# A change to a kernel

A Trainium2 kernel in raw Bass. Each change is traced through the code before it is run; then its result is given, and at the end why.

## The inputs

From the reference program:

~~~python
D_MODEL = 1024
BATCH = 1
SEQ = 256
DEPTH = 2
HEAD_DIM = 64
QBLOCK = 128
ROPE_THETA = 10000.0
PLE_DIM = 256
LN_EPS = 1e-5
RMS_EPS = 1e-6
NEG = -1e30
BIG = 1e30
A_HEADS = 8
IDX_HEADS = 8
IDX_DIM = 64
DSA_TOPK_MAX = 256
B_HEADS = 8
CMP_LEN = 32
CMP_STRIDE = 16
SEL_LEN = 32
SEL_BLOCKS_MAX = 8
WINDOW = 512
C_HEADS = 16
FORGET_BIAS_INIT = 3.0
N_EXPERTS = 64
TOP_K = 8
N_GROUPS = 8
TOPK_GROUPS = 4
D_EXPERT = 256
ROUTED_SCALE = 2.5
EXPERT_BLOCK = 256
N_EVEN = (DEPTH + 1) // 2
N_ODD = DEPTH // 2
ALPHA = (2.0 * DEPTH) ** 0.25
BETA = (8.0 * DEPTH) ** -0.25
MIX_A = A_HEADS * HEAD_DIM
MIX_B = B_HEADS * HEAD_DIM
MIX_EVEN = MIX_A + MIX_B
MIX_ODD = C_HEADS * HEAD_DIM
EVEN_SPLITS = (MIX_A, HEAD_DIM, HEAD_DIM, IDX_HEADS * IDX_DIM, IDX_DIM, IDX_HEADS, MIX_B, 6 * HEAD_DIM, 3 * B_HEADS)
EVEN_COLS = sum(EVEN_SPLITS)
ODD_SPLITS = (MIX_ODD, MIX_ODD, MIX_ODD, C_HEADS)
ODD_COLS = sum(ODD_SPLITS)
kernel_name = 'hybrid_dsa_nsa_fox_moe_trunk'
~~~

The reference program's inputs, by name, type and shape:

~~~text
x: float32 [1, 256, 1024]
p: float32 [2, 1, 256, 256]
ev_w_in: float32 [1, 1024, 2144]
ev_b_gate: float32 [1, 24]
ev_cmp_pos_k: float32 [1, 32, 64]
ev_cmp_w1_k: float32 [1, 2048, 64]
ev_cmp_w2_k: float32 [1, 64, 64]
ev_cmp_pos_v: float32 [1, 32, 64]
ev_cmp_w1_v: float32 [1, 2048, 64]
ev_cmp_w2_v: float32 [1, 64, 64]
ev_w_o: float32 [1, 1024, 1024]
od_w_in: float32 [1, 1024, 3088]
od_b_f: float32 [1, 16]
od_w_o: float32 [1, 1024, 1024]
ln1_g: float32 [2, 1024]
ln1_b: float32 [2, 1024]
ln2_g: float32 [2, 1024]
ln2_b: float32 [2, 1024]
router_w: float32 [2, 1024, 64]
router_bias: float32 [2, 64]
exp_w1: float32 [2, 64, 1024, 256]
exp_w3: float32 [2, 64, 1024, 256]
exp_w2: float32 [2, 64, 256, 1024]
sh_w1: float32 [2, 1024, 256]
sh_w3: float32 [2, 1024, 256]
sh_w2: float32 [2, 256, 1024]
ple_w_gate: float32 [2, 1024, 1024]
ple_w_proj: float32 [2, 256, 1024]
ple_norm_g: float32 [2, 1024]
~~~

## The kernel

This version passes the check below. Parts that the changes do not touch are left out, as marked.

~~~python
from contextlib import ExitStack
import numpy as np
import concourse.bass as bass
from concourse import mybir
ALU = mybir.AluOpType
ACT = mybir.ActivationFunctionType
F32 = mybir.dt.float32
AX_X = mybir.AxisListType.X
P = 128
D = 1024
DC = D // P
SEQ = 256
NT = SEQ // P
DEPTH = 2
HD = 64
# ... lines 16 to 18 left out
NEG = -1e30
TAKEN = -3e38
ALPHA = (2.0 * DEPTH) ** 0.25
SCALE = HD ** -0.5
HEADS = 8
FOX_HEADS = 16
IDX_SCALE = (8 * 64) ** -0.5
TOPK_KEYS = 64
CMP_LEN = 32
CMP_STRIDE = 16
N_CMP = (SEQ - CMP_LEN) // CMP_STRIDE + 1
CMP_PAD = 16
# ... lines 31 to 36 left out
QA, KA, VA, QI, KI, WI, QB, KC, VC, KS, VS, KW, VW, GB = (
    0, 512, 576, 640, 1152, 1216, 1224, 1736, 1800, 1864, 1928, 1992, 2056, 2120)
EVEN_COLS = 2144
# ... lines 40 to 44 left out
PIECE = 512
UNROLL = 4
C_ID = 0
C_CAUSAL = C_ID + P
C_TRI = C_CAUSAL + SEQ
C_COS = C_TRI + 2 * SEQ
C_SIN = C_COS + NT * 32
C_CCOS = C_SIN + NT * 32
C_CSIN = C_CCOS + 32
C_CBIAS = C_CSIN + 32
C_CVALID = C_CBIAS + NT * CMP_PAD
C_REP = C_CVALID + NT * CMP_PAD
C_BD = C_REP + P
# ... lines 58 to 65 stand in the diff
    t[:, C_ID:C_ID + P] = np.eye(P)
    t[:, C_CAUSAL + P:C_CAUSAL + SEQ] = np.where(r[None, :] > r[:, None], NEG, 0.0)
    for c in range(NT):
        tok, pos = c * P + r, np.arange(SEQ)
# ... lines 70 to 74 left out
    for c in range(NT):
# ... lines 76 to 79 left out
        t[:, C_CBIAS + CMP_PAD * c:C_CBIAS + CMP_PAD * (c + 1)] = np.where(ok, 0.0, NEG)
        t[:, C_CVALID + CMP_PAD * c:C_CVALID + CMP_PAD * (c + 1)] = ok
    t[:N_CMP, C_CCOS:C_CCOS + 32] = cos[last]
    t[:N_CMP, C_CSIN:C_CSIN + 32] = sin[last]
# ... lines 84 to 90 stand in the diff
    t[:, C_IOTA:C_IOTA + SLOTS] = np.arange(SLOTS)
    return t
def build_trunk(nc, a, out):
    with ExitStack() as ctx:
        def sb(name, *shape):
            return ctx.enter_context(nc.sbuf_tensor(name, [P, *shape], F32))
        sems = {}
        def sem(name):
            if name not in sems:
                sems[name] = ctx.enter_context(nc.semaphore(name))
            return sems[name]
        ps = ctx.enter_context(nc.psum_tensor("ps", [P, 8, 512], F32))
        ring = sb("ring", RING, SLOT)
        const = sb("const", C_END)
        x_tok = sb("x_tok", NT, D)
        xT = sb("xT", DC, SEQ)
        proj = sb("proj", NT, EVEN_COLS)
        qkT = sb("qkT", 17, SEQ)
        roped = sb("roped", NT, 2048)
        pT = sb("pT", 2, 1024)
        o_tok = sb("o_tok", NT, D)
        gb_row = sb("gb_row", 2, D)
# ... lines 113 to 117 left out
        small = sb("small", 1024)
        stats = sb("stats", NT, 2, 6)
        selbias = sb("selbias", NT, SEQ)
# ... lines 121 to 123 left out
        scores = roped[:, :, :].rearrange("p t n -> p (t n)").rearrange("p (u n) -> p u n", u=4)
        cmp_w1 = o_tok[:, :, :].rearrange("p t n -> p (t n)").rearrange("p (l f) -> p l f", l=CMP_LEN)
# ... lines 126 to 133 stand in the diff
        logf = small[:, 64:64 + NT * FOX_HEADS].rearrange("p (t n) -> p t n", t=NT)
        aug_k = small[:, 256:512]
        proj_flat = proj[:, :, :].rearrange("p t n -> p (t n)")
        aug_q = proj_flat[:, NT * D:NT * D + 8 * SEQ].rearrange("p (h n) -> p h n", h=8)
        aug_d = small[:, 512:768]
# ... lines 139 to 146 left out
        chosen = roped[:, 1, 0:128].rearrange("p (t n) -> p t n", t=NT)
        place = roped[:, 1, 128:256].rearrange("p (t n) -> p t n", t=NT)
        gates_over = roped[:, 1, 256:384].rearrange("p (t n) -> p t n", t=NT)
# ... lines 150 to 156 stand in the diff
        coef_h = rows[:, 32:40]
# ... lines 158 to 160 left out
        best8 = rows[:, 48:56]
# ... lines 162 to 164 left out
        gate_sig = rows[:, 136:184]
        cmp_m = rows[:, 184:200]
# ... lines 167 to 170 left out
        peT = rows[:, 456:488]
# ... lines 172 to 179 stand in the diff
        def static_item(parts, release):
            items.append((parts, release))
        def piece(w, c0, c1):
# ... lines 183 to 189 stand in the diff
        shared_item = {}
        for L in range(DEPTH):
# ... lines 192 to 218 left out
        for k, (parts, _) in enumerate(items):
# ... lines 220 to 224 left out
        def wait_item(eng, k):
            eng.wait_ge(w_loaded[k % RING], loaded[k])
        UP_N = DC * FE
        DOWN0 = 2 * UP_N
        def ffn_views(slot):
            w1 = ring[:, slot, 0:UP_N].rearrange("p (c f) -> p c f", c=DC)
# ... lines 231 to 236 stand in the diff
            def up_load(slot, w1, w3):
# ... lines 238 to 251 left out
            sp.dma_start(const[:, :], a["const"]).then_inc(sem("const_loaded"), 16)
# ... lines 253 to 294 left out
        def _(pool):
            pool.memset(small[:, 0:1024], 0.0).then_inc(sem("small_zero"), 1)
            pool.dma_start(bgate[:, :], a["ev_b_gate"][0].partition_broadcast(P)).then_inc(sem("bias_loaded"), 16)
            pool.dma_start(fox_b[:, :], a["od_b_f"][0].partition_broadcast(P)).then_inc(sem("bias_loaded"), 16)
            pe_t = qkT[:, 16, 0:2 * HD]
            pool.dma_start(pe_t[0:CMP_LEN, 0:HD], a["ev_cmp_pos_k"][0]).then_inc(sem("cmp_loaded"), 16)
            pool.dma_start(pe_t[0:CMP_LEN, HD:2 * HD], a["ev_cmp_pos_v"][0]).then_inc(sem("cmp_loaded"), 16)
            pool.dma_start(cmp_w1[0:HD], a["ev_cmp_w1_k"][0].rearrange("(l d) f -> d l f", d=HD)).then_inc(sem("cmp_loaded"), 16)
            pool.dma_start(cmp_w1[HD:P], a["ev_cmp_w1_v"][0].rearrange("(l d) f -> d l f", d=HD)).then_inc(sem("cmp_loaded"), 16)
# ... lines 304 to 310 stand in the diff
                    pool.wait_ge(sem(f"pT_tp{L - 1}"), NT)
# ... lines 312 to 325 stand in the diff
                 1: [("fox", t, g) for t in range(NT) for g in range(4)]}
        BRANCH = {"sel": (20, 28, VS), "win": (20, 30, VW), "dsa": (0, 8, VA)}
        def n_keys(t):
            return (t + 1) * P
# ... lines 330 to 332 left out
        def _(pe):
# ... lines 334 to 342 left out
                pe.wait_ge(sem("xT_dve"), NT * (j + 1))
# ... lines 344 to 349 stand in the diff
                        if u >= 2:
                            pe.wait_ge(sem(f"sc_biased{L}"), u - 1)
                        for s, h in enumerate(unit_slots(g)):
# ... lines 353 to 359 stand in the diff
                                                start=False, stop=True)
                            else:
                                q0, k0, _ = BRANCH[what]
# ... lines 363 to 394 left out
            pe.wait_ge(sem("const_loaded"), 16)
            for L in range(DEPTH):
# ... lines 397 to 402 left out
                transpose_x(3 * L, x_tok, ready)
# ... lines 404 to 410 stand in the diff
                        for t in range(NT):
                            if j >= 2:
                                pe.wait_ge(sem(f"proj_t{t}_{L}"), j - 1)
                            for c in range(DC):
# ... lines 415 to 471 stand in the diff
                        if n >= 4:
# ... lines 473 to 480 stand in the diff
                    w = slot_view(k, FOX_HEADS, DC)
                    for t in range(NT):
# ... lines 483 to 485 left out
                        ins.then_inc(sem(f"proj_mm{L}"), 1)
# ... lines 487 to 697 left out
        def _(act):
            def copy_T(name, count):
                for t in range(NT):
                    act.wait_ge(sem("xT_tp"), count + t + 1)
                    act.activation(xT[:, 0:4, t * P:(t + 1) * P],
                                   ps[:, 2 * t, :].rearrange("p (c n) -> p c n", c=4),
                                   ACT.Copy).then_inc(sem(name), 1)
            def attention(L):
                units = UNITS[L % 2]
                for u in range(len(units) + 1):
                    if u < len(units):
                        what, t, g = units[u]
                        K = n_keys(t)
                        act.wait_ge(sem(f"sc_max{L}"), u + 1)
                        for s, h in enumerate(unit_slots(g)):
                            ins = act.activation(scores[:, u % 2, s * K:(s + 1) * K], scores[:, u % 2, s * K:(s + 1) * K],
# ... lines 714 to 719 stand in the diff
                        act.wait_ge(sem(f"pT_tp{L}u"), v + 1)
# ... lines 721 to 723 left out
                        act.activation(pT[:, v % 2, 0:n], ps[:, 4:6, :].rearrange("p b n -> p (b n)")[:, 0:n],
                                       ACT.Copy).then_inc(sem(f"pT_copied{L}"), 1)
# ... lines 726 to 733 left out
            for L in range(DEPTH):
# ... lines 735 to 776 stand in the diff
                    act.wait_ge(sem("fox_abs"), 1)
# ... lines 778 to 780 left out
                    for j in range(4):
                        act.wait_ge(sem(f"proj_mm{L}"), NT + 2 * j + 1)
                        act.activation(qkT[:, 4 * j:4 * j + 2, :], ps[:, 2 * j % 4, :], ACT.Copy)\
                           .then_inc(sem(f"proj_t0_{L}"), 1)
                    for j in range(2):
                        act.wait_ge(sem(f"proj_mm{L}"), NT + 8 + 2 * j + 1)
# ... lines 787 to 876 left out
        def _(dve):
            step = [0]
            rs_count = [0]
            chain = sem("dve_step")
            def seq(ins):
                step[0] += 1
                ins.then_inc(chain, 1)
                dve.wait_ge(chain, step[0])
            def copy_T(name, count):
                for t in range(NT):
                    dve.wait_ge(sem("xT_tp"), count + t + 1)
# ... lines 888 to 905 stand in the diff
# ... lines 906 to 920 left out
                    if u >= 2 and u % 2 == 1:
# ... lines 922 to 927 left out
                        if what in ("sel", "win"):
                            br = 1 if what == "sel" else 2
                            gate = gate_sig.rearrange("p (t h b) -> p t h b", t=NT, b=3)[:, t, :, br]
# ... lines 931 to 942 left out
                        else:
                            c0 = 0 if what == "dsa" else 512 * (g // 2)
# ... lines 945 to 957 left out
            def layer_norm(L, which, other):
                j = 3 * L + which - 1
                for t in range(NT):
# ... lines 961 to 969 left out
                    dve.wait_ge(sem("gb_loaded"), 32 * (j + 1))
# ... lines 971 to 973 left out
                    dve.engine_nop().then_inc(sem("gb_used"), 1)
            tp = 0
            dve.wait_ge(sem("const_loaded"), 16)
            for L in range(DEPTH):
# ... lines 978 to 1085 stand in the diff
                    z = fox_zb
                    dve.tensor_tensor(z.rearrange("p (t n) -> p t n", t=NT), ps[:, 6, 0:NT * FOX_HEADS].rearrange("p (t n) -> p t n", t=NT),
                                          fox_b[:, :].unsqueeze(1).to_broadcast([P, NT, FOX_HEADS]), ALU.add)\
# ... lines 1089 to 1092 left out
                    dve.tensor_tensor(logf.rearrange("p t n -> p (t n)"), z, fox_t, ALU.subtract).then_inc(sem("logf"), 1)
# ... lines 1094 to 1152 left out
                dve.tensor_reduce(over_row, place, mybir.AxisListType.XY, ALU.max).then_inc(sem("place_max"), 1)
# ... lines 1154 to 1192 left out
                dve.wait_ge(sem("place_all"), L + 1)
# ... lines 1194 to 1226 left out
                    dve.wait_ge(sem("gb_loaded"), 32 * (3 * L + 3))
                    seq(dve.scalar_tensor_tensor(y_acc[:, t, :], ps[:, 4 + 2 * t:6 + 2 * t, :].rearrange("p b n -> p (b n)"),
                                                 rstd, gb_row[:, 0, :], ALU.mult, ALU.mult))
                    dve.engine_nop().then_inc(sem("gb_used"), 1)
# ... lines 1231 to 1254 left out
~~~

## The check

Each version is built for the chip and then run in the instruction-level simulator with its race detector on. The run must end, and the outputs must be finite and agree with the reference within bounds. A version can fail by a data race, a semaphore race, a deadlock, NaN or inf, wrong values, a read of memory that it has not written, or a refusal by the build. The simulator fills memory that was never written with NaN and refuses most reads of bytes that still belong to an earlier tile. The race detector takes semaphore waits and drains, with what follows from them, as order. Queue order serves between TensorE's matmuls and transposes, except in the row-tile case below; on another engine it does not order a compute instruction's write after an earlier compute instruction's read, whatever the distance. It also counts as data races, when nothing orders them, two engines on one PSUM bank and 32-partition quadrant, reads included; two matmuls from different row tiles of one tiling mode into one bank and quadrant; and two Pool instructions in which different Q7 cores both read or both write the same 16 partitions, the cores being counted from each operand's start partition. A wait on an engine's compute instruction covers its earlier compute instructions. Most reads of SBUF or PSUM bytes last written under another tensor's name are refused, padding included.

## Change 1, to the kernel above

~~~diff
--- before.py
+++ after.py
@@ -58,8 +58,6 @@
 C_DELTA = C_BD + HEADS
 C_IOTA = C_DELTA + FOX_HEADS // 2
 C_END = C_IOTA + SLOTS
-def slot_head(s):
-    return 2 * (s % 4) + s // 4
 def constant_table():
     t = np.zeros((P, C_END), np.float32)
     r = np.arange(P)
@@ -84,7 +82,7 @@
     for c in range(CMP_PAD):
         t[c, C_REP + c:C_REP + P:CMP_PAD] = 1.0
     for s in range(HEADS):
-        t[s * CMP_PAD:(s + 1) * CMP_PAD, C_BD + slot_head(s)] = 1.0
+        t[s * CMP_PAD:(s + 1) * CMP_PAD, C_BD + s] = 1.0
     for h in range(FOX_HEADS):
         t[64 * (h % 2) + h, C_DELTA + h // 2] = 1.0
         t[64 * (h % 2) + 32 + h, C_DELTA + h // 2] = -1.0
@@ -126,8 +124,11 @@
         h_silu_all = roped[:, 0, 0:512]
         h_all = roped[:, 0, 512:1024]
         y_acc = o_tok
-        cmp_blk = selbias[:, :, :].rearrange("p t n -> p (t n)")[:, 0:CMP_LEN * N_CMP].rearrange("p (l c) -> p l c", l=CMP_LEN)
+        tmp_o = sb("tmp_o", 512)[:, :]
+        cmp_blk = tmp_o[:, 0:CMP_LEN * N_CMP].rearrange("p (l n) -> p l n", l=CMP_LEN)
+        rope_tmp = sb("rope_tmp", SEQ)
         cmp_s = small[:, 512:768].rearrange("p (t n) -> p t n", t=NT)
+        cmp_all = cmp_s.rearrange("p t (s c) -> p (t s) c", s=8)
         small_pT = small[:, 768:1024].rearrange("p (t n) -> p t n", t=NT)
         v_bd = pT[:, 0, 0:512]
         v_fox = proj[:, :, :].rearrange("p t n -> p (t n)")[:, 0:NT * D].rearrange("p (t n) -> p t n", t=NT)
@@ -150,7 +151,7 @@
         over_row = rows[:, 490:491]
         over_all = rows[:, 491:492]
         ple_pT = pT[:, 0, 0:512].rearrange("p (c n) -> p c n", c=2)
-        relu_buf = pT[:, 1, 0:512].rearrange("p (b n) -> p b n", b=2)
+        relu_buf = pT[:, :, :].rearrange("p a n -> p (a n)").rearrange("p (b n) -> p b n", b=8)
         neg_max = rows[:, 0:8].rearrange("p (u s) -> p u s", u=2)
         denom = rows[:, 8:24].rearrange("p (u s) -> p u s", u=2)
         coef = rows[:, 24:32]
@@ -172,8 +173,6 @@
         var_eps = rows[:, 488:489]
         newton = rows[:, 489:490]
         kvT = small[:, 512:768]
-        tmp_o = sb("tmp_o", 512)[:, :]
-        o_tok_tmp = tmp_o
         ident = const[:, C_ID:C_ID + P]
         block = ctx.enter_context(nc.Block())
         items = []
@@ -183,7 +182,7 @@
             n = c1 - c0
             return ((0, DC * n), (DC, n), w.rearrange("(p c) n -> p c n", c=DC)[:, :, c0:c1])
         proj_pieces = {
-            0: [(c, min(c + PIECE, EVEN_COLS)) for c in range(0, EVEN_COLS, PIECE)],
+            0: [(512, 1024), (1024, 1536), (0, 512), (1536, 2048), (2048, EVEN_COLS)],
             1: [(3 * D, ODD_COLS)] + [(c, c + PIECE) for c in range(0, 3 * D, PIECE)],
         }
         first_item = {}
@@ -231,6 +230,21 @@
             w3 = ring[:, slot, UP_N:2 * UP_N].rearrange("p (c f) -> p c f", c=DC)
             w2 = ring[:, slot, DOWN0:DOWN0 + 2 * D].rearrange("p (c n) -> p c n", c=2)
             return w1, w3, w2
+        QKT_BATCHES = [((5, 6, 7, 8), 0), ((9,), 2), ((0, 1, 2, 3), 0), ((4,), 2), ((10, 11, 12, 13), 0), ((14, 15), 2)]
+        def rope_views(t, src, n, dst):
+            return (proj[:, t, src:src + n * HD].rearrange("p (n h k) -> p n h k", n=n, h=2),
+                    roped[:, t, dst * HD:(dst + n) * HD].rearrange("p (n h k) -> p n h k", n=n, h=2),
+                    const[:, C_COS + 32 * t:C_COS + 32 * t + 32], const[:, C_SIN + 32 * t:C_SIN + 32 * t + 32])
+        def rope(eng, step, src, dst, cs, sn, tmp, rows_=P):
+            n = src.shape[1]
+            c = cs.unsqueeze(1).unsqueeze(1)
+            s = sn.unsqueeze(1).to_broadcast([rows_, n, 32])
+            tmp = tmp[0:rows_, 0:n * 32].rearrange("p (n k) -> p n k", n=n)
+            step(eng.tensor_tensor(tmp, src[:, :, 1, :], s, ALU.mult))
+            step(eng.tensor_tensor(dst, src, c.to_broadcast([rows_, n, 2, 32]), ALU.mult))
+            step(eng.tensor_tensor(dst[:, :, 0, :], dst[:, :, 0, :], tmp, ALU.subtract))
+            step(eng.tensor_tensor(tmp, src[:, :, 0, :], s, ALU.mult))
+            return eng.tensor_tensor(dst[:, :, 1, :], dst[:, :, 1, :], tmp, ALU.add)
         @block.sync
         def _(sp):
             rows_of = "(p c) f -> p (c f)"
@@ -304,7 +318,7 @@
             pool.wait_ge(sem("small_zero"), 1)
             pool.dma_start(small[0:HD, 0:HD], a["ev_cmp_w2_k"][0]).then_inc(sem("cmp_loaded"), 16)
             pool.dma_start(small[0:HD, HD:2 * HD], a["ev_cmp_w2_v"][0]).then_inc(sem("cmp_loaded"), 16)
-            for L in range(DEPTH):
+            def load_layer(L):
                 if L:
                     pool.wait_ge(sem(f"router_mm{L - 1}"), NT)
                     pool.wait_ge(sem(f"router_dve{L - 1}"), NT)
@@ -312,14 +326,35 @@
                 pool.dma_start(router_w[:, :, :], a["router_w"][L].rearrange("(p c) n -> p c n", c=DC)).then_inc(sem("layer_loaded"), 16)
                 pool.dma_start(router_b[:, :], a["router_bias"][L].partition_broadcast(P)).then_inc(sem("layer_loaded"), 16)
                 pool.dma_start(p_tok[:, :, :], a["p"][L, 0].rearrange("(t p) n -> p t n", p=P)).then_inc(sem("layer_loaded"), 16)
-                for n, (g, b) in enumerate((("ln1_g", "ln1_b"), ("ln2_g", "ln2_b"), ("ple_norm_g", None))):
-                    if n == 1:
-                        pool.wait_ge(sem("place_max"), L + 1)
-                        pool.partition_all_reduce(over_all, over_row, P, bass.bass_isa.ReduceOp.max).then_inc(sem("place_all"), 1)
-                    if 3 * L + n:
-                        pool.wait_ge(sem("gb_used"), NT * (3 * L + n))
-                    pool.dma_start(gb_row[:, 0, :], a[g][L].partition_broadcast(P)).then_inc(sem("gb_loaded"), 16)
-                    pool.dma_start(gb_row[:, 1, :], a[b or g][L].partition_broadcast(P)).then_inc(sem("gb_loaded"), 16)
+                load_rows(L, 0)
+            def load_rows(L, n):
+                g, b = (("ln1_g", "ln1_b"), ("ln2_g", "ln2_b"), ("ple_norm_g", "ple_norm_g"))[n]
+                if 3 * L + n:
+                    pool.wait_ge(sem("gb_used"), NT * (3 * L + n))
+                pool.dma_start(gb_row[:, 0, :], a[g][L].partition_broadcast(P)).then_inc(sem("gb_loaded"), 16)
+                pool.dma_start(gb_row[:, 1, :], a[b][L].partition_broadcast(P)).then_inc(sem("gb_loaded"), 16)
+            load_layer(0)
+            steps = [0]
+            def step(ins):
+                steps[0] += 1
+                ins.then_inc(sem("pool_step"), 1)
+                pool.wait_ge(sem("pool_step"), steps[0])
+            pool.wait_ge(sem("const_loaded"), 16)
+            for n, (src, heads, dst) in enumerate(((QB, 8, 20), (KS, 1, 28), (KW, 1, 30))):
+                for t in range(NT):
+                    pool.wait_ge(sem(f"proj_t{t}_0"), (4, 4, 5)[n])
+                    ins = rope(pool, step, *rope_views(t, src, heads, dst), rope_tmp[:, :])
+                    if t < NT - 1:
+                        step(ins)
+                ins.then_inc(sem("roped_nsa"), 1)
+                pool.wait_ge(sem("roped_nsa"), n + 1)
+            for L in range(DEPTH):
+                if L:
+                    load_layer(L)
+                pool.wait_ge(sem("place_max"), L + 1)
+                pool.partition_all_reduce(over_all, over_row, P, bass.bass_isa.ReduceOp.max).then_inc(sem("place_all"), 1)
+                load_rows(L, 1)
+                load_rows(L, 2)
         UNITS = {0: [("sel", t, g) for t in range(NT) for g in range(2)]
                  + [("win", t, g) for t in range(NT) for g in range(2)]
                  + [("dsa", t, g) for t in range(NT) for g in range(2)],
@@ -344,6 +379,17 @@
             def attention(L):
                 units = UNITS[L % 2]
                 for u in range(len(units) + 2):
+                    if L == 0 and u == 1:
+                        pe.wait_ge(sem("cmp_p"), NT)
+                        for tt in range(NT):
+                            ins = pe.transpose(ps[:, 6, tt * P:(tt + 1) * P], cmp_s[:, tt, :], ident)
+                        ins.then_inc(sem("cmp_pT"), 1)
+                    if L == 0 and u == 2:
+                        pe.wait_ge(sem("cmp_pT_copied"), 1)
+                        for tt in range(NT):
+                            ins = pe.matmul(ps[:, 6 + tt, :], small_pT[:, tt, :], v_bd, start=True, stop=True)
+                        ins.then_inc(sem("cmp_o"), 1)
+                        pe.wait_ge(sem("cmp_out"), NT)
                     if u < len(units):
                         what, t, g = units[u]
                         K = n_keys(t)
@@ -353,7 +399,7 @@
                             o = ps[:, 2 * (u % 2) + s // 2, (s % 2) * K:(s % 2 + 1) * K]
                             r = slice(HD * (h % 2), HD * (h % 2) + HD)
                             if what == "fox":
-                                ra = slice(HD * (h % 2), HD * (h % 2) + 48)
+                                ra = r
                                 ins = pe.matmul(o, qkT[r, h // 2, t * P:(t + 1) * P], qkT[r, 8 + h // 2, 0:K],
                                                 start=True, stop=False)
                                 ins = pe.matmul(o, aug_q[ra, h // 2, t * P:(t + 1) * P], aug_k[ra, 0:K],
@@ -404,7 +450,8 @@
                 wait_xT(3 * L)
                 n = 0
                 if L % 2 == 0:
-                    for j, (c0, c1) in enumerate(proj_pieces[0]):
+                    def project(j):
+                        c0, c1 = proj_pieces[0][j]
                         k = first_item[L] + j
                         wait_item(pe, k)
                         w = slot_view(k, c1 - c0, DC)
@@ -415,57 +462,28 @@
                                 ins = pe.matmul(ps[:, 4 + (2 * j + t) % 4, 0:c1 - c0], xT[:, c, t * P:(t + 1) * P],
                                                 w[:, c, :], start=(c == 0), stop=(c == DC - 1))
                             ins.then_inc(sem(f"proj_mm{L}"), 1)
-                    for m in range(4):
-                        pe.wait_ge(sem(f"roped{L}"), (1, 3, 4, 5)[m])
-                        pe.wait_ge(sem(f"dup{L}"), (0, 2, 2, 4)[m]) if m else None
-                        if m >= 2:
-                            pe.wait_ge(sem(f"qkT_copied{L}"), m - 1)
-                        for b in range(4):
+                    def transpose_pairs(m):
+                        blocks, bank = QKT_BATCHES[m]
+                        for n, b in enumerate(blocks):
                             for t in range(NT):
-                                ins = pe.transpose(ps[:, 2 * (m % 2) + b // 2, (b % 2) * SEQ + t * P:(b % 2) * SEQ + (t + 1) * P],
-                                                   roped[:, t, (4 * m + b) * P:(4 * m + b + 1) * P], ident)
-                        ins.then_inc(sem(f"qkT_tp{L}"), 1)
-                    pe.wait_ge(sem(f"proj_t0_{L}"), 5)
-                    pe.wait_ge(sem(f"proj_t1_{L}"), 5)
+                                ins = pe.transpose(ps[:, bank + n // 2, (n % 2) * SEQ + t * P:(n % 2) * SEQ + (t + 1) * P],
+                                                   roped[:, t, b * P:(b + 1) * P], ident)
+                        ins.then_inc(sem("qkT_tp"), 1)
+                    for j in range(3):
+                        project(j)
+                    pe.wait_ge(sem("roped_dsa"), 1)
+                    pe.wait_ge(sem("dup"), 1)
+                    transpose_pairs(0)
+                    transpose_pairs(1)
+                    project(3)
                     for t in range(NT):
-                        pe.transpose(ps[:, 4, t * P:(t + 1) * P], proj[:, t, KC:KC + P], ident)
+                        pe.wait_ge(sem(f"proj_t{t}_0"), 4)
+                    for t in range(NT):
+                        pe.transpose(ps[:, 6, t * P:(t + 1) * P], proj[:, t, KC:KC + P], ident)
                     pe.wait_ge(sem("cmp_loaded"), 96)
-                    pe.transpose(ps[:, 5, 0:CMP_LEN], qkT[0:CMP_LEN, 16, 0:P], ident[0:CMP_LEN, 0:CMP_LEN])\
+                    pe.transpose(ps[:, 7, 0:CMP_LEN], qkT[0:CMP_LEN, 16, 0:P], ident[0:CMP_LEN, 0:CMP_LEN])\
                         .then_inc(sem("cmp_tp"), 1)
-                    pe.wait_ge(sem("cmp_blk"), 1)
-                    for half in range(2):
-                        r = slice(HD * half, HD * half + HD)
-                        for l in range(CMP_LEN):
-                            ins = pe.matmul(ps[0:HD, 6 + half, 0:N_CMP], cmp_w1[r, l, :],
-                                            cmp_blk[r, l, :], start=(l == 0), stop=(l == CMP_LEN - 1))
-                    ins.then_inc(sem("cmp_h"), 1)
-                    pe.wait_ge(sem("cmp_hs"), 1)
-                    for half in range(2):
-                        ins = pe.matmul(ps[0:N_CMP, 4, half * HD:(half + 1) * HD],
-                                        small[0:HD, 128 + 16 * half:128 + 16 * half + N_CMP],
-                                        small[0:HD, half * HD:(half + 1) * HD], start=True, stop=True)
-                    ins.then_inc(sem("cmp_kv"), 1)
-                    pe.wait_ge(sem("cmp_roped"), 1)
-                    pe.transpose(ps[:, 5, 0:CMP_PAD], small[0:CMP_PAD, 256:384], ident[0:CMP_PAD, 0:CMP_PAD])
-                    pe.matmul(ps[:, 6, 0:HD], const[0:CMP_PAD, C_REP:C_REP + P], small[0:CMP_PAD, 384:448],
-                              start=True, stop=True).then_inc(sem("cmp_rep"), 1)
-                    pe.wait_ge(sem("cmp_kT"), 1)
-                    pe.wait_ge(sem(f"qkT_copied{L}"), 4)
-                    for t in range(NT):
-                        for h in range(HEADS):
-                            r = slice(HD * (h % 2), HD * (h % 2) + HD)
-                            c0 = t * 64 + (h // 2) * CMP_PAD
-                            ins = pe.matmul(ps[:, 4 + h % 2, c0:c0 + CMP_PAD], qkT[r, (20 + h) // 2, t * P:(t + 1) * P],
-                                            small[r, 448:448 + CMP_PAD], start=True, stop=True)
-                    ins.then_inc(sem("cmp_sc"), 1)
-                    pe.wait_ge(sem("cmp_p"), NT)
-                    for t in range(NT):
-                        ins = pe.transpose(ps[:, 4, t * P:(t + 1) * P], cmp_s[:, t, :], ident)
-                    ins.then_inc(sem("cmp_pT"), 1)
-                    pe.wait_ge(sem("cmp_pT_copied"), 1)
-                    for t in range(NT):
-                        ins = pe.matmul(ps[:, 6 + t, :], small_pT[:, t, :], v_bd, start=True, stop=True)
-                    ins.then_inc(sem("cmp_o"), 1)
+                    pe.wait_ge(sem("qkT_copied"), 2)
                     for n in range(NT * HEADS):
                         t, h = n // HEADS, n % HEADS
                         r = slice(HD * (h % 2), HD * (h % 2) + HD)
@@ -473,8 +491,42 @@
                             pe.wait_ge(sem("idx_relu"), n - 3)
                         pe.matmul(ps[:, n % 4, 0:n_keys(t)], qkT[r, (10 + h) // 2, t * P:(t + 1) * P],
                                   qkT[r, 9, 0:n_keys(t)], start=True, stop=True).then_inc(sem("idx_mm"), 1)
+                    pe.wait_ge(sem("cmp_blk"), 1)
+                    for l in range(CMP_LEN):
+                        for half in range(2):
+                            r = slice(HD * half, HD * half + HD)
+                            ins = pe.matmul(ps[0:HD, 6 + half, 0:N_CMP], cmp_w1[r, l, :],
+                                            cmp_blk[r, l, :], start=(l == 0), stop=(l == CMP_LEN - 1))
+                    ins.then_inc(sem("cmp_h"), 1)
+                    project(4)
+                    pe.wait_ge(sem("cmp_hs"), 1)
+                    for half in range(2):
+                        ins = pe.matmul(ps[0:N_CMP, 6, half * HD:(half + 1) * HD],
+                                        small[0:HD, 128 + 16 * half:128 + 16 * half + N_CMP],
+                                        small[0:HD, half * HD:(half + 1) * HD], start=True, stop=True)
+                    ins.then_inc(sem("cmp_kv"), 1)
+                    pe.wait_ge(sem("roped_dsa"), 3)
+                    pe.wait_ge(sem("dup"), 2)
                     pe.wait_ge(sem("idx_relu"), NT * HEADS)
-                    pe.wait_ge(sem("cmp_out"), NT)
+                    transpose_pairs(2)
+                    transpose_pairs(3)
+                    pe.wait_ge(sem("cmp_roped"), 1)
+                    pe.transpose(ps[:, 7, 0:CMP_PAD], small[0:CMP_PAD, 256:384], ident[0:CMP_PAD, 0:CMP_PAD])
+                    pe.matmul(ps[:, 6, 0:HD], const[0:CMP_PAD, C_REP:C_REP + P], small[0:CMP_PAD, 384:448],
+                              start=True, stop=True).then_inc(sem("cmp_rep"), 1)
+                    pe.wait_ge(sem("roped_nsa"), 3)
+                    pe.wait_ge(sem("dup"), 4)
+                    pe.wait_ge(sem("qkT_copied"), 4)
+                    transpose_pairs(4)
+                    transpose_pairs(5)
+                    pe.wait_ge(sem("cmp_kT"), 1)
+                    pe.wait_ge(sem("qkT_copied"), 6)
+                    for t in range(NT):
+                        for j in range(HEADS // 2):
+                            c0 = t * P + 2 * j * CMP_PAD
+                            ins = pe.matmul(ps[:, 7, c0:c0 + 2 * CMP_PAD], qkT[:, 10 + j, t * P:(t + 1) * P],
+                                            small[:, 448:448 + 2 * CMP_PAD], start=True, stop=True)
+                    ins.then_inc(sem("cmp_sc"), 1)
                 else:
                     k = first_item[L]
                     wait_item(pe, k)
@@ -714,6 +766,9 @@
                                                  ACT.Exp, bias=neg_max[:, u % 2, s:s + 1],
                                                  accum_out=denom[:, (u // 2) % 2, 4 * (u % 2) + s:4 * (u % 2) + s + 1])
                         ins.then_inc(sem(f"sc_exp{L}"), 1)
+                        if L == 0 and u == 0:
+                            act.wait_ge(sem("cmp_pT"), 1)
+                            act.activation(small_pT, ps[:, 6, 0:SEQ], ACT.Copy).then_inc(sem("cmp_pT_copied"), 1)
                     if u >= 1:
                         v = u - 1
                         t = units[v][1]
@@ -735,42 +790,52 @@
                 copy_T("xT_act", tp)
                 tp += NT
                 if L % 2 == 0:
-                    for j, (c0, c1) in enumerate(proj_pieces[0]):
-                        act.wait_ge(sem(f"proj_mm{L}"), 2 * j + 1)
-                        act.activation(proj[:, 0, c0:c1], ps[:, 4 + 2 * j % 4, 0:c1 - c0], ACT.Copy)\
-                           .then_inc(sem(f"proj_t0_{L}"), 1)
-                    dups = ((1, 8, 9), (2, 18, 19), (4, 28, 29), (5, 30, 31))
-                    for need, s, d in dups[0:2]:
-                        act.wait_ge(sem(f"roped{L}"), (need + 1 if need == 1 else 3))
-                        act.activation(roped[:, :, d * HD:(d + 1) * HD], roped[:, :, s * HD:(s + 1) * HD], ACT.Copy)\
-                           .then_inc(sem(f"dup{L}"), 1)
-                    for m in range(4):
-                        if m == 3:
-                            for need, s, d in dups[2:4]:
-                                act.wait_ge(sem(f"roped{L}"), 5)
-                                act.activation(roped[:, :, d * HD:(d + 1) * HD], roped[:, :, s * HD:(s + 1) * HD], ACT.Copy)\
-                                   .then_inc(sem(f"dup{L}"), 1)
-                        act.wait_ge(sem(f"qkT_tp{L}"), m + 1)
-                        act.activation(qkT[:, 4 * m:4 * m + 4, :],
-                                       ps[:, 2 * (m % 2):2 * (m % 2) + 2, :].rearrange("p b (c n) -> p (b c) n", c=2),
-                                       ACT.Copy).then_inc(sem(f"qkT_copied{L}"), 1)
+                    def copy_piece(j):
+                        c0, c1 = proj_pieces[0][j]
+                        for t in range(NT):
+                            act.wait_ge(sem(f"proj_mm{L}"), 2 * j + t + 1)
+                            act.activation(proj[:, t, c0:c1], ps[:, 4 + (2 * j + t) % 4, 0:c1 - c0], ACT.Copy)\
+                               .then_inc(sem(f"proj_t{t}_{L}"), 1)
+                    def duplicate(name, need, src):
+                        act.wait_ge(sem(name), need)
+                        act.activation(roped[:, :, (src + 1) * HD:(src + 2) * HD], roped[:, :, src * HD:(src + 1) * HD],
+                                       ACT.Copy).then_inc(sem("dup"), 1)
+                    def copy_pairs(m):
+                        blocks, bank = QKT_BATCHES[m]
+                        n = len(blocks)
+                        act.wait_ge(sem("qkT_tp"), m + 1)
+                        act.activation(qkT[:, blocks[0]:blocks[0] + n, :],
+                                       ps[:, bank:bank + 2, :].rearrange("p b (c n) -> p (b c) n", c=2)[:, 0:n, :],
+                                       ACT.Copy).then_inc(sem("qkT_copied"), 1)
+                    for j in range(3):
+                        copy_piece(j)
+                    duplicate("roped_dsa", 1, 18)
+                    copy_pairs(0)
+                    copy_pairs(1)
+                    copy_piece(3)
+                    for n in range(NT * HEADS):
+                        t = n // HEADS
+                        act.wait_ge(sem("idx_mm"), n + 1)
+                        if n >= 8:
+                            act.wait_ge(sem("idx_acc"), n - 7)
+                        act.activation(relu_buf[:, n % 8, 0:n_keys(t)], ps[:, n % 4, 0:n_keys(t)], ACT.Relu)\
+                           .then_inc(sem("idx_relu"), 1)
                     act.wait_ge(sem("cmp_h"), 1)
                     act.activation(small[0:HD, 160:160 + N_CMP], ps[0:HD, 6, 0:N_CMP], ACT.Exp, scale=-1.0)
                     act.activation(small[0:HD, 176:176 + N_CMP], ps[0:HD, 7, 0:N_CMP], ACT.Exp, scale=-1.0)\
                        .then_inc(sem("cmp_exp"), 1)
+                    copy_piece(4)
+                    duplicate("roped_dsa", 3, 8)
+                    copy_pairs(2)
+                    copy_pairs(3)
+                    duplicate("roped_nsa", 2, 28)
+                    duplicate("roped_nsa", 3, 30)
+                    copy_pairs(4)
+                    copy_pairs(5)
                     act.wait_ge(sem("gate_z"), 1)
                     act.activation(gate_sig, gate_sig, ACT.Exp, scale=-1.0).then_inc(sem("gate_e"), 1)
                     act.wait_ge(sem("cmp_sub"), 1)
                     act.activation(cmp_s, cmp_s, ACT.Exp).then_inc(sem("cmp_e"), 1)
-                    act.wait_ge(sem("cmp_pT"), 1)
-                    act.activation(small_pT, ps[:, 4, 0:SEQ], ACT.Copy).then_inc(sem("cmp_pT_copied"), 1)
-                    for n in range(NT * HEADS):
-                        t = n // HEADS
-                        act.wait_ge(sem("idx_mm"), n + 1)
-                        if n >= 2:
-                            act.wait_ge(sem("idx_acc"), n - 1)
-                        act.activation(relu_buf[:, n % 2, 0:n_keys(t)], ps[:, n % 4, 0:n_keys(t)], ACT.Relu)\
-                           .then_inc(sem("idx_relu"), 1)
                 else:
                     act.wait_ge(sem("fox_z"), 1)
                     act.activation(fox_t, fox_zb, ACT.Abs).then_inc(sem("fox_abs"), 1)
@@ -888,18 +953,47 @@
                     dve.tensor_copy(xT[:, 4:8, t * P:(t + 1) * P],
                                     ps[:, 2 * t + 1, :].rearrange("p (c n) -> p c n", c=4))\
                        .then_inc(sem(name), 1)
-            def rope(t, src, n, dst, cs, sn, rows_=P, tmp=None):
-                c = cs.unsqueeze(1).unsqueeze(1)
-                s = sn.unsqueeze(1)
-                tmp = tmp if tmp is not None else o_tok_tmp[0:rows_, 0:n * 32].rearrange("p (n k) -> p n k", n=n)
-                seq(dve.tensor_tensor(dst, src, c.to_broadcast([rows_, n, 2, 32]), ALU.mult))
-                seq(dve.tensor_tensor(tmp, src[:, :, 1, :], s.to_broadcast([rows_, n, 32]), ALU.mult))
-                seq(dve.tensor_tensor(dst[:, :, 0, :], dst[:, :, 0, :], tmp, ALU.subtract))
-                seq(dve.tensor_tensor(tmp, src[:, :, 0, :], s.to_broadcast([rows_, n, 32]), ALU.mult))
-                return dve.tensor_tensor(dst[:, :, 1, :], dst[:, :, 1, :], tmp, ALU.add)
+            def topk_round(n):
+                t = n // 8
+                K = n_keys(t)
+                s = selbias[:, t, 0:K]
+                causal = const[:, C_CAUSAL + SEQ - K:C_CAUSAL + SEQ]
+                if n % 8 == 0:
+                    seq(dve.scalar_tensor_tensor(s, s, IDX_SCALE, causal, ALU.mult, ALU.add))
+                seq(dve.max(best8, s))
+                seq(dve.match_replace(s, best8, s, TAKEN))
+                if n % 8 == 7:
+                    seq(dve.tensor_scalar(s, s, TAKEN, 1.0, ALU.is_equal, ALU.subtract))
+                    seq(dve.scalar_tensor_tensor(s, s, -NEG, causal, ALU.mult, ALU.add))
+            def cmp_probs():
+                dve.wait_ge(sem("cmp_e"), 1)
+                seq(dve.tensor_reduce(cmp_m, cmp_all, AX_X, ALU.add))
+                for t in range(NT):
+                    sc = cmp_s[:, t, :].rearrange("p (s c) -> p s c", s=8)
+                    dve.tensor_tensor(sc, sc, const[:, C_CVALID + t * CMP_PAD:C_CVALID + (t + 1) * CMP_PAD]
+                                      .unsqueeze(1).to_broadcast([P, 8, CMP_PAD]), ALU.mult).then_inc(sem("cmp_p"), 1)
+                dve.wait_ge(sem("gate_e"), 1)
+                seq(dve.tensor_scalar(gate_sig, gate_sig, 1.0, None, ALU.add))
+                seq(dve.reciprocal(gate_sig, gate_sig))
+                seq(dve.reciprocal(cmp_m, cmp_m))
+            def cmp_outputs():
+                for t in range(NT):
+                    gate = gate_sig.rearrange("p (t h b) -> p t h b", t=NT, b=3)[:, t, :, 0]
+                    seq(dve.tensor_tensor(coef_h, cmp_m[:, 8 * t:8 * t + 8], gate, ALU.mult))
+                    dve.wait_ge(sem("cmp_o"), 1)
+                    dve.tensor_tensor(o_tok[:, t, 512:1024].rearrange("p (h d) -> p h d", h=8),
+                                      ps[:, 6 + t, :].rearrange("p (h d) -> p h d", h=8),
+                                      coef_h.unsqueeze(2).to_broadcast([P, 8, HD]), ALU.mult).then_inc(sem("cmp_out"), 1)
+                    dve.wait_ge(sem("cmp_out"), t + 1)
             def attention(L):
                 units = UNITS[L % 2]
                 for u in range(len(units) + 2):
+                    if L == 0 and u == 1:
+                        cmp_probs()
+                    if L == 0 and u == 2:
+                        cmp_outputs()
+                    if L == 0 and u < 8:
+                        topk_round(8 + u)
                     if u < len(units):
                         what, t, g = units[u]
                         K = n_keys(t)
@@ -978,108 +1072,76 @@
                 copy_T("xT_dve", tp)
                 tp += NT
                 if L % 2 == 0:
-                    for j, (c0, c1) in enumerate(proj_pieces[0]):
-                        dve.wait_ge(sem(f"proj_mm{L}"), 2 * j + 2)
-                        dve.tensor_copy(proj[:, 1, c0:c1], ps[:, 4 + (2 * j + 1) % 4, 0:c1 - c0])\
-                           .then_inc(sem(f"proj_t1_{L}"), 1)
-                    dve.wait_ge(sem(f"proj_t0_{L}"), 5)
-                    dve.wait_ge(sem(f"proj_t1_{L}"), 5)
-                    for groups in (((QA, 8, 0),), ((KA, 1, 8),), ((QI, 9, 10),), ((QB, 8, 20),), ((KS, 1, 28), (KW, 1, 30))):
-                        for src, n, dst in groups:
-                            for t in range(NT):
-                                ins = rope(t, proj[:, t, src:src + n * HD].rearrange("p (n h k) -> p n h k", n=n, h=2), n,
-                                           roped[:, t, dst * HD:(dst + n) * HD].rearrange("p (n h k) -> p n h k", n=n, h=2),
-                                           const[:, C_COS + 32 * t:C_COS + 32 * t + 32],
-                                           const[:, C_SIN + 32 * t:C_SIN + 32 * t + 32])
-                                if t == NT - 1 and (src, n, dst) == groups[-1]:
-                                    ins.then_inc(sem(f"roped{L}"), 1)
-                                else:
-                                    seq(ins)
-                        dve.wait_ge(sem(f"roped{L}"), 1) if groups[0][0] == QA else None
-                    dve.wait_ge(sem(f"roped{L}"), 5)
+                    for n, (src, heads, dst) in enumerate(((QI, 9, 10), (QA, 8, 0), (KA, 1, 8))):
+                        for t in range(NT):
+                            dve.wait_ge(sem(f"proj_t{t}_{L}"), (2, 3, 3)[n])
+                            ins = rope(dve, seq, *rope_views(t, src, heads, dst), tmp_o)
+                            if t < NT - 1:
+                                seq(ins)
+                        ins.then_inc(sem("roped_dsa"), 1)
+                        dve.wait_ge(sem("roped_dsa"), n + 1)
                     dve.wait_ge(sem("cmp_tp"), 1)
-                    seq(dve.tensor_copy(kvT, ps[:, 4, 0:SEQ]))
-                    seq(dve.tensor_copy(peT, ps[:, 5, 0:CMP_LEN]))
-                    for c in range(N_CMP):
-                        ins = dve.tensor_tensor(cmp_blk[:, :, c], kvT[:, c * CMP_STRIDE:c * CMP_STRIDE + CMP_LEN], peT, ALU.add)
+                    seq(dve.tensor_copy(kvT, ps[:, 6, 0:SEQ]))
+                    seq(dve.tensor_copy(peT, ps[:, 7, 0:CMP_LEN]))
+                    strides = kvT.rearrange("p (g r) -> p r g", r=CMP_STRIDE)
+                    for half in range(2):
+                        rows_l = slice(half * CMP_STRIDE, (half + 1) * CMP_STRIDE)
+                        ins = dve.tensor_tensor(cmp_blk[:, rows_l, :], strides[:, :, half:half + N_CMP],
+                                                peT[:, rows_l].unsqueeze(2).to_broadcast([P, CMP_STRIDE, N_CMP]), ALU.add)
                     ins.then_inc(sem("cmp_blk"), 1)
+                    for n in range(NT * HEADS):
+                        t, h = n // HEADS, n % HEADS
+                        K = n_keys(t)
+                        dve.wait_ge(sem("idx_relu"), n + 1)
+                        w = proj[:, t, WI + h:WI + h + 1]
+                        if h == 0:
+                            ins = dve.tensor_scalar(selbias[:, t, 0:K], relu_buf[:, n % 8, 0:K], w, None, ALU.mult)
+                        else:
+                            ins = dve.scalar_tensor_tensor(selbias[:, t, 0:K], relu_buf[:, n % 8, 0:K], w,
+                                                           selbias[:, t, 0:K], ALU.mult, ALU.add)
+                        ins.then_inc(sem("idx_acc"), 1)
+                        dve.wait_ge(sem("idx_acc"), n + 1)
                     dve.wait_ge(sem("cmp_exp"), 1)
                     seq(dve.tensor_scalar(small[0:HD, 160:192], small[0:HD, 160:192], 1.0, None, ALU.add))
                     seq(dve.reciprocal(small[0:HD, 160:192], small[0:HD, 160:192]))
                     dve.tensor_tensor(small[0:HD, 128:128 + N_CMP], ps[0:HD, 6, 0:N_CMP], small[0:HD, 160:160 + N_CMP], ALU.mult)
                     dve.tensor_tensor(small[0:HD, 144:144 + N_CMP], ps[0:HD, 7, 0:N_CMP], small[0:HD, 176:176 + N_CMP], ALU.mult)\
                        .then_inc(sem("cmp_hs"), 1)
+                    topk_round(0)
+                    topk_round(1)
                     dve.wait_ge(sem("cmp_kv"), 1)
-                    seq(dve.tensor_copy(small[0:N_CMP, 384:448], ps[0:N_CMP, 4, HD:P]))
-                    seq(rope(0, ps[0:N_CMP, 4, 0:HD].rearrange("p (n h k) -> p n h k", n=1, h=2), 1,
+                    seq(dve.tensor_copy(small[0:N_CMP, 384:448], ps[0:N_CMP, 6, HD:P]))
+                    seq(rope(dve, seq, ps[0:N_CMP, 6, 0:HD].rearrange("p (n h k) -> p n h k", n=1, h=2),
                              small[0:N_CMP, 256:320].rearrange("p (n h k) -> p n h k", n=1, h=2),
-                             const[0:N_CMP, C_CCOS:C_CCOS + 32], const[0:N_CMP, C_CSIN:C_CSIN + 32], rows_=N_CMP,
-                             tmp=small[0:N_CMP, 192:224].rearrange("p (n k) -> p n k", n=1)))
+                             const[0:N_CMP, C_CCOS:C_CCOS + 32], const[0:N_CMP, C_CSIN:C_CSIN + 32],
+                             small[:, 192:224], rows_=N_CMP))
                     dve.tensor_copy(small[0:N_CMP, 320:384], small[0:N_CMP, 256:320]).then_inc(sem("cmp_roped"), 1)
+                    for n in range(2, 8):
+                        topk_round(n)
+                    dve.wait_ge(sem("cmp_rep"), 1)
+                    dve.tensor_copy(small[0:HD, 448:448 + CMP_PAD], ps[0:HD, 7, 0:CMP_PAD])
+                    dve.tensor_copy(small[HD:P, 448 + CMP_PAD:448 + 2 * CMP_PAD], ps[HD:P, 7, 0:CMP_PAD])\
+                       .then_inc(sem("cmp_kT"), 1)
+                    ins = dve.tensor_tensor(v_bd.rearrange("p (h d) -> p h d", h=8),
+                                            ps[:, 6, 0:HD].unsqueeze(1).to_broadcast([P, 8, HD]),
+                                            const[:, C_BD:C_BD + HEADS].unsqueeze(2).to_broadcast([P, 8, HD]), ALU.mult)
+                    ins.then_inc(sem("v_bd"), 1)
                     dve.wait_ge(sem("bias_loaded"), 32)
+                    for t in range(NT):
+                        dve.wait_ge(sem(f"proj_t{t}_{L}"), 5)
                     dve.tensor_tensor(gate_sig.rearrange("p (t n) -> p t n", t=NT), proj[:, :, GB:GB + 24],
                                       bgate[:, :].unsqueeze(1).to_broadcast([P, NT, 24]), ALU.add).then_inc(sem("gate_z"), 1)
-                    dve.wait_ge(sem("cmp_rep"), 1)
-                    dve.tensor_copy(small[:, 448:448 + CMP_PAD], ps[:, 5, 0:CMP_PAD]).then_inc(sem("cmp_kT"), 1)
-                    for h in range(HEADS):
-                        ins = dve.tensor_scalar(v_bd[:, h * HD:(h + 1) * HD], ps[:, 6, 0:HD],
-                                                const[:, C_BD + h:C_BD + h + 1], None, ALU.mult)
-                    ins.then_inc(sem("v_bd_dve"), 1)
                     dve.wait_ge(sem("cmp_sc"), 1)
-                    for b in range(2):
-                        for t in range(NT):
-                            sc = cmp_s[:, t, b * 64:(b + 1) * 64].rearrange("p (s c) -> p s c", s=4)
-                            ins = dve.scalar_tensor_tensor(
-                                sc, ps[:, 4 + b, t * 64:(t + 1) * 64].rearrange("p (s c) -> p s c", s=4), SCALE,
-                                const[:, C_CBIAS + t * CMP_PAD:C_CBIAS + (t + 1) * CMP_PAD].unsqueeze(1).to_broadcast([P, 4, CMP_PAD]),
-                                ALU.mult, ALU.add)
+                    for t in range(NT):
+                        ins = dve.scalar_tensor_tensor(
+                            cmp_s[:, t, :].rearrange("p (s c) -> p s c", s=8),
+                            ps[:, 7, t * P:(t + 1) * P].rearrange("p (s c) -> p s c", s=8), SCALE,
+                            const[:, C_CBIAS + t * CMP_PAD:C_CBIAS + (t + 1) * CMP_PAD].unsqueeze(1).to_broadcast([P, 8, CMP_PAD]),
+                            ALU.mult, ALU.add)
                     seq(ins)
-                    sall = cmp_s.rearrange("p t (s c) -> p (t s) c", s=8)
-                    seq(dve.tensor_reduce(cmp_m, sall, AX_X, ALU.max, negate=True))
-                    dve.tensor_tensor(sall, sall, cmp_m.unsqueeze(2).to_broadcast([P, 16, CMP_PAD]), ALU.add)\
+                    seq(dve.tensor_reduce(cmp_m, cmp_all, AX_X, ALU.max, negate=True))
+                    dve.tensor_tensor(cmp_all, cmp_all, cmp_m.unsqueeze(2).to_broadcast([P, 16, CMP_PAD]), ALU.add)\
                        .then_inc(sem("cmp_sub"), 1)
-                    dve.wait_ge(sem("cmp_e"), 1)
-                    seq(dve.tensor_reduce(cmp_m, sall, AX_X, ALU.add))
-                    for t in range(NT):
-                        sc = cmp_s[:, t, :].rearrange("p (s c) -> p s c", s=8)
-                        dve.tensor_tensor(sc, sc, const[:, C_CVALID + t * CMP_PAD:C_CVALID + (t + 1) * CMP_PAD]
-                                          .unsqueeze(1).to_broadcast([P, 8, CMP_PAD]), ALU.mult).then_inc(sem("cmp_p"), 1)
-                    dve.wait_ge(sem("gate_e"), 1)
-                    seq(dve.tensor_scalar(gate_sig, gate_sig, 1.0, None, ALU.add))
-                    seq(dve.reciprocal(gate_sig, gate_sig))
-                    seq(dve.reciprocal(cmp_m, cmp_m))
-                    for t in range(NT):
-                        gate = gate_sig.rearrange("p (t h b) -> p t h b", t=NT, b=3)[:, t, :, 0]
-                        seq(dve.tensor_tensor(coef_h.rearrange("p (j b) -> p j b", b=2),
-                                              cmp_m[:, 8 * t:8 * t + 8].rearrange("p (b j) -> p j b", b=2),
-                                              gate.rearrange("p (j b) -> p j b", b=2), ALU.mult))
-                        dve.wait_ge(sem("cmp_o"), 1)
-                        dve.tensor_tensor(o_tok[:, t, 512:1024].rearrange("p (h d) -> p h d", h=8),
-                                          ps[:, 6 + t, :].rearrange("p (h d) -> p h d", h=8),
-                                          coef_h.unsqueeze(2).to_broadcast([P, 8, HD]), ALU.mult).then_inc(sem("cmp_out"), 1)
-                        dve.wait_ge(sem("cmp_out"), t + 1)
-                    for n in range(NT * HEADS):
-                        t, h = n // HEADS, n % HEADS
-                        K = n_keys(t)
-                        dve.wait_ge(sem("idx_relu"), n + 1)
-                        w = proj[:, t, WI + h:WI + h + 1]
-                        if h == 0:
-                            ins = dve.tensor_scalar(selbias[:, t, 0:K], relu_buf[:, n % 2, 0:K], w, None, ALU.mult)
-                        else:
-                            ins = dve.scalar_tensor_tensor(selbias[:, t, 0:K], relu_buf[:, n % 2, 0:K], w,
-                                                           selbias[:, t, 0:K], ALU.mult, ALU.add)
-                        ins.then_inc(sem("idx_acc"), 1)
-                        dve.wait_ge(sem("idx_acc"), n + 1)
-                    for t in range(NT):
-                        K = n_keys(t)
-                        s = selbias[:, t, 0:K]
-                        causal = const[:, C_CAUSAL + SEQ - K:C_CAUSAL + SEQ]
-                        seq(dve.scalar_tensor_tensor(s, s, IDX_SCALE, causal, ALU.mult, ALU.add))
-                        for _ in range(TOPK_KEYS // 8):
-                            seq(dve.max(best8, s))
-                            seq(dve.match_replace(s, best8, s, TAKEN))
-                        seq(dve.tensor_scalar(s, s, TAKEN, 1.0, ALU.is_equal, ALU.subtract))
-                        seq(dve.scalar_tensor_tensor(s, s, -NEG, causal, ALU.mult, ALU.add))
                 else:
                     for t in range(NT):
                         dve.wait_ge(sem(f"proj_mm{L}"), t + 1)
~~~

### Trace

1. Hunks in order.
- `slot_head` goes; `C_BD` becomes head = slot.
- `cmp_blk` moves from `selbias` to `tmp_o`; new `rope_tmp` [P,256]; new `cmp_all`; `relu_buf` becomes all of `pT` as 8 x 256.
- Projection pieces are reordered; `QKT_BATCHES`, `rope_views` and a shared `rope` appear.
- Pool gets `load_layer`, `load_rows`, `pool_step`, and the rope of QB, KS and KW (`roped_nsa`).
- PE `attention(0)` takes the compressed transpose (u=1, bank 6) and the output matmul (u=2, banks 6 and 7); the fox `ra` becomes 64 rows.
- The PE layer-0 body is reordered over banks 0 to 7, with a block-diagonal `cmp_sc`.
- ACT copies both token tiles, runs eight relu slots, and copies `small_pT` at u=0.
- DVE gets `topk_round`, `cmp_probs`, `cmp_outputs` and reordered index work.

2. Do the new pieces cover each reader? Piece order is 512:1024, 1024:1536, 0:512, 1536:2048, 2048:2144. QI 640:1216 needs pieces 0 and 1, wait 2. QA and KA 0:576 need 0 and 2, wait 3. QB 1224:1736 needs 1 and 3, wait 4. KS ends at 1992, wait 4. KW ends at 2056, wait 5. KC:KC+128 ends at 1864, PE waits 4. GB waits 5. All are covered.

3. Projection banks are `4 + (2j+t)%4`: j=0 4,5; j=1 6,7; j=2 4,5; j=3 6,7; j=4 4,5. For j=4 the wait is `proj_t >= 3`, so piece 2 has been copied. The KC transposes enter bank 6, and the `qkT` transpose after them bank 7, after both counts reach 4. This closes.

4. Pool rope: the scratch for eight heads is 256 columns, exactly `rope_tmp`. Each operation passes through `pool_step` or `roped_nsa`. All operands start at partition 0 in SBUF, so each Q7 core keeps its own partitions. Every byte of the scratch is written before it is read. DVE rope of nine heads uses 288 of the 512 columns in `tmp_o`. ACT duplicates 28 at `roped_nsa` 2 and 30 at 3, after the Pool writes. Closed.

5. QK transposes: batch 0 uses banks 0 and 1, batch 1 bank 2. Index matmuls take banks 0 to 3 after `qkT_copied` 2. Batches 2 and 3 follow `idx_relu` 16; batches 4 and 5 follow `qkT_copied` 4; attention follows 6. Blocks 5 to 8 hold roped heads 10 to 17 and block 9 holds 18 and 19, matching `(10+h)//2` and `qkT[r, 9]`. Closed.

6. Relu ring: at n=8 ACT waits `idx_acc >= 1`, which frees slot 0; at n=15 it waits 8, which frees slot 7. PE at n=4 waits `idx_relu >= 1`. The last `idx_acc` wait is 16, before DVE writes `v_bd`. Relu against `v_bd` is ordered.

7. `cmp_blk`: `tmp_o` needs 32 x 15 = 480 columns. `strides[:, r, half + c]` is token 16(c+half)+r, the right window. DVE's rope uses of `tmp_o` end before, through `roped_dsa` 3. The first-layer matmuls from row tiles 0 and 64 use banks 6 and 7 respectively, so no shared bank.

8. Compressed chain: `cmp_kv` writes bank 6 after `cmp_hs`; bank 7 is reused after DVE has read it. `cmp_kT` fills rows 0:64 at columns 448:464 and rows 64:128 at 464:480; the other halves come from Pool's memset of `small`. A full 128-row product thus yields heads 2j and 2j+1 at columns `t*P + 32j`. DVE reads slot = head, matching `C_BD + s` and `cmp_m[:, 8t:8t+8]`. Values agree.

9. Does a wait cycle exist? PE's index loop needs ACT relus. Those need `idx_acc` from n=8 on, and DVE reaches that loop after `cmp_tp`, which PE issued earlier. Then come `cmp_h`, `cmp_exp`, `cmp_hs`, `cmp_kv`, `cmp_roped`, `cmp_rep`, `cmp_kT`, `cmp_sc`, `cmp_sub`, `cmp_e` in turn. In attention, DVE u=1 gives `cmp_p`, PE u=1 gives `cmp_pT`, ACT at u=0 after its exponentials gives `cmp_pT_copied`, PE u=2 gives `cmp_o`, and DVE u=2 gives `cmp_out`. No cycle shows.

10. Bank 6 at u=1: DVE's last read, for `v_bd`, precedes `cmp_p` on DVE, and PE waits `cmp_p`. `pe.wait_ge(sem("cmp_out"), NT)` follows the reads of banks 6 and 7. Banks 4 and 5 are free because `roped_nsa` 3 follows `proj_t` 5. Closed.

11. What happens to `v_bd` now that its reader has moved? It is `pT[:, 0, 0:512]`. Its reader is `pe.matmul(ps[:, 6 + tt, :], small_pT[:, tt, :], v_bd, ...)` at PE u=2. ACT at u=1 has v=0, waits `pT_tp0u >= 1` and runs `act.activation(pT[:, v % 2, 0:n], ...)`, writing from `pT[:, 0, 0]`. Unit 0 is `("sel", 0, 0)`, four slots of 128 keys, so n is 512 by that count: the same bytes.

12. Does anything order the ACT write after the matmul? ACT's printed waits before it are `sc_max` 2 (DVE u=1, before `cmp_outputs`), `cmp_pT` 1 and `pT_tp0u` 1. None needs `cmp_o`. In the other direction, PE u=2 waits only `cmp_pT_copied` 1, from ACT at u=0. PE's transposes of unit 0 are left out. In a loop of `len(units) + 2` trips they belong at u=1, with the value matmul at u=2, matching ACT's `v = u - 1`. Then `pT_tp0u` 1 is raised before the `v_bd` matmul, and read and write are unordered. The Trainium skill's overview page says engines run in parallel and meet only through semaphores. If the transposes instead stood at PE u=2, their increment would cover the matmul; lines 363 to 394 and 721 to 723 cannot be checked.

13. `denom`, `neg_max` and `scores` do not touch `small_pT` or `cmp_s`. `topk_round(8..15)` finishes by u=7, before the `dsa` units at u=8. The former cover for `v_bd`, with `cmp_o` ahead of all attention, is gone.

14. Fox `ra` of 64 rows: `C_DELTA` is zero in rows 48:64 and 112:128, so an `aug_q` scaled over all partitions is zero there. Those writes are left out, so it remains a lesser doubt. The row tile matches that of the `qkT` matmul.

15. Weighing: ordering, banks, layouts and counts close nearly everywhere. The fault met first is ACT's copy of unit 0's probabilities into `pT[:, 0, 0:512]`, with no order against PE's `v_bd` read. Next, and weaker, is the 64-row fox operand. The forecast is a data race in layer 0's attention, conditional on the usual place of the transposes at u=1.

Verdict before the run: it fails with a data race (chance of passing: 27 in 100).

### Result

The version failed with a data race.

~~~text
RaceCondition: Single-core race (core 0)
WRITE(pT) without proper synchronization with prior op READ(pT) which is PE instruction #239, but this WRITE is only synchronized with PE instructions through #237.
Prior Instruction I-718 :  PE Matmult out=[dt.float32@ps_set+3584:[[4096, 128], [1, 512]]] in=[dt.float32@pT_set:[[2048, 128], [1, 512]], dt.float32@small_set+896:[[1024, 128], [1, 128]]] start_tensor_calc=True stop_tensor_calc=True tile_size=(128, 128) tile_position=(0, 0)  update:S[cmp_o]++1
Current Instruction I-3112 : ACT Activation wait:S[pT_tp0u]>=1 out=[dt.float32@pT_set:[[2048, 128], [1, 512]]] in=[dt.float32@ps_set+2048:[[4096, 128], [1, 512]], 0, 1, 0] func=ActivationFunctionType.Copy  update:S[pT_copied0]++1
~~~

## Trying a fix

Steps 11 and 12 found it: ACT I-3112, released by `pT_tp0u` 1, copies unit 0 over `v_bd` in `pT`; its order reaches PE #237, not the reader #239 (I-718), which raises `cmp_o`. ACT needs that completion.

~~~diff
--- before.py
+++ after.py
@@ -770,4 +770,6 @@
                             act.wait_ge(sem("cmp_pT"), 1)
                             act.activation(small_pT, ps[:, 6, 0:SEQ], ACT.Copy).then_inc(sem("cmp_pT_copied"), 1)
+                        if L == 0 and u == 1:
+                            act.wait_ge(sem("cmp_o"), 1)
                     if u >= 1:
                         v = u - 1
~~~

The `cmp_o` increment follows both `v_bd` matmuls, so the wait orders them before the copy. PE reaches them with `cmp_pT_copied` from ACT at u=0, and DVE's `cmp_outputs` needs only `cmp_o`, so no printed cycle arises. Left-out PE lines likely need no `pT_copied` before u=2. The remaining risk is a later fault, above all the 64-row fox operand, whose `aug_q` writes are left out. Chance of passing: 82 in 100.

The patched version passed the check.

The run confirms that the added `cmp_o` wait closes the race with no deadlock or wrong value in the simulator; the patched version was not run on a chip. It cures the fault and keeps the change, giving up the overlap of ACT's unit 0 copy with the `v_bd` matmuls. A separate `v_bd` tensor is another place, if SBUF has room. "needs only `cmp_o`" is too strict: `cmp_outputs` also waits on DVE's own `dve_step` and `cmp_out`. The remark on left-out PE lines was a guess.

## Why change 1 failed

When another engine writes over a shared buffer that a compute instruction reads, the write must be ordered after the last such read: by a wait, direct or through a chain of waits and drains, on the reader or on a later compute instruction of its engine. This follows from the check's rule that a wait on an engine's compute instruction covers its earlier compute instructions; a wait on an instruction before the reader does not cover the reader. Before the change, the compressed output matmuls preceded all of attention, so ACT's first wait there covered them.

A chip could be harmed: the Trainium skill's overview calls unsynchronized concurrent access by parallel engines a real hazard. The overwrite could corrupt the compressed output. Whether timing would expose it was not run.

The trace in hindsight. Steps 11 and 12 decided it and hold. Step 2 has a false number: KS is columns 1864:1928, so it ends at 1928, not 1992; its wait of 4 is still right. Step 12 rested on left-out lines for unit 0's transposes. The message settles that doubt: ACT's wait for `pT_tp0u` reaches only #237, so the increment precedes #239. Step 14's doubt about the 64-row fox operand is settled for this check, since the patched version keeps `ra = r` and passes.

To carry over. When a matmul is moved into a software-pipelined loop and its operand aliases one half of a double buffer, find the first loop write to that half and check that the waits at or before that write cover the matmul, directly or through other engines, by the matmul's own increment or that of a compute instruction or drain issued after it on its engine.
